# A change to a kernel

A Trainium2 kernel in Tile for eight cores. Each change is traced through the code before it is run; then its result is given, and at the end why.

## The inputs

From the reference program:

~~~python
D_MODEL = 1024
BATCH = 1
SEQ = 512
DEPTH = 2
HEAD_DIM = 64
A_Q_HEADS = 8
A_KV_HEADS = 2
A_GROUP = A_Q_HEADS // A_KV_HEADS
A_WINDOW = 128
A_BLOCK = 128
B_HEADS = 8
GRID_W = 64
NA_KH = 8
NA_KW = 16
RET_HEADS = 8
RET_DK = D_MODEL // RET_HEADS
RET_DV = 2 * D_MODEL // RET_HEADS
RET_CHUNK = 128
D_FF = 4 * D_MODEL
N_EVEN = (DEPTH + 1) // 2
N_ODD = DEPTH // 2
EVEN_SPLITS = (A_Q_HEADS * HEAD_DIM, A_KV_HEADS * HEAD_DIM, A_KV_HEADS * HEAD_DIM,
               B_HEADS * HEAD_DIM, B_HEADS * HEAD_DIM, B_HEADS * HEAD_DIM)
EVEN_IN = sum(EVEN_SPLITS)
EVEN_MIX = (A_Q_HEADS + B_HEADS) * HEAD_DIM
ODD_SPLITS = (RET_HEADS * RET_DK, RET_HEADS * RET_DK, RET_HEADS * RET_DV, RET_HEADS * RET_DV)
ODD_IN = sum(ODD_SPLITS)
ODD_MIX = RET_HEADS * RET_DV
RMS_EPS = 1e-6
GN_EPS = 1e-5
kernel_name = 'hybrid_swa_natten_retention_encoder'
_drawn_inputs = setup_float32
def setup_float32(seed: int = 0) -> dict:
    key = jax.random.key(0)
    ks = jax.random.split(key, 20)
    f32 = jnp.float32
    def nrm(k, shape, scale):
        return jax.random.normal(k, shape, f32) * scale
    def gain(k, shape):
        return 1.0 + 0.02 * jax.random.normal(k, shape, f32)
    hr = jnp.arange(RET_HEADS, dtype=f32)
    gamma = 1.0 - 2.0 ** (-5.0 - hr)
    base_logit = jnp.log(gamma) - jnp.log1p(-gamma)
    return {
        'x': nrm(ks[0], (BATCH, SEQ, D_MODEL), 1.0),
        'attn_norm_e': gain(ks[1], (N_EVEN, D_MODEL)),
        'w_in_e': nrm(ks[2], (N_EVEN, D_MODEL, EVEN_IN), D_MODEL ** -0.5),
        'q_norm_a': gain(ks[3], (N_EVEN, HEAD_DIM)),
        'k_norm_a': gain(ks[4], (N_EVEN, HEAD_DIM)),
        'sink_a': nrm(ks[5], (N_EVEN, A_Q_HEADS), 0.5),
        'q_norm_b': gain(ks[6], (N_EVEN, HEAD_DIM)),
        'k_norm_b': gain(ks[7], (N_EVEN, HEAD_DIM)),
        'rpb_b': nrm(ks[8], (N_EVEN, B_HEADS, 2 * NA_KH - 1, 2 * NA_KW - 1), 0.02),
        'w_out_e': nrm(ks[9], (N_EVEN, EVEN_MIX, D_MODEL), EVEN_MIX ** -0.5),
        'ret_norm_o': gain(ks[10], (N_ODD, D_MODEL)),
        'w_in_o': nrm(ks[11], (N_ODD, D_MODEL, ODD_IN), D_MODEL ** -0.5),
        'decay_fwd_o': base_logit[None] + nrm(ks[12], (N_ODD, RET_HEADS), 0.05),
        'decay_bwd_o': base_logit[None] + nrm(ks[13], (N_ODD, RET_HEADS), 0.05),
        'ret_gn_o': gain(ks[14], (N_ODD, ODD_MIX)),
        'w_out_o': nrm(ks[15], (N_ODD, ODD_MIX, D_MODEL), ODD_MIX ** -0.5),
        'mlp_norm': gain(ks[16], (DEPTH, D_MODEL)),
        'w_mlp_in': nrm(ks[17], (DEPTH, D_MODEL, D_FF), D_MODEL ** -0.5),
        'w_mlp_out': nrm(ks[18], (DEPTH, D_FF, D_MODEL), D_FF ** -0.5),
    }
def setup_float32(seed=0):
    import zlib
    import numpy as np
    out = dict(_drawn_inputs(seed))
    spreads = {}
    factors = {'attn_norm_e': 6.672,
     'q_norm_a': 8.0,
     'k_norm_a': 8.0,
     'sink_a': 8.0,
     'q_norm_b': 8.0,
     'k_norm_b': 8.0,
     'rpb_b': 8.0,
     'ret_norm_o': 3.334,
     'ret_gn_o': 22.415,
     'mlp_norm': 7.427}
    for name, (base, spread) in spreads.items():
        noise = np.random.default_rng([zlib.crc32(name.encode()), seed]).standard_normal(out[name].shape)
        drawn = base * np.exp(spread * noise) if base else spread * noise
        out[name] = __import__('jax').numpy.asarray(drawn.astype(out[name].dtype))
    for name, factor in factors.items():
        out[name] = (out[name] * factor).astype(out[name].dtype)
    return out
def setup_inputs():
    return {k: jnp.asarray(v).astype(jnp.bfloat16) for k, v in setup_float32(0).items()}
~~~

## The kernel

This version passes the check below.

~~~python
import math
import ml_dtypes
import numpy as np
import concourse.bass as bass
from concourse import mybir
BF = mybir.dt.bfloat16
FH = mybir.dt.float16
F32 = mybir.dt.float32
AF = mybir.ActivationFunctionType
OP = mybir.AluOpType
AX = mybir.AxisListType
GROUP = [list(range(8))]
NEG = -1e30
def input_shard_spec():
    c = ("core_a", "core_b", "hbm")
    return {
        "sink_a": (None, c),
        "rpb_b": (None, c, None, None),
        "decay_fwd_o": (None, c),
        "decay_bwd_o": (None, c),
        "ret_gn_o": (None, c),
        "w_mlp_in": (None, None, c),
        "w_mlp_out": (None, c, None),
        "w_out_o": (None, c, None),
    }
def _tables():
    p = np.arange(128)[:, None]
    rel = np.arange(384)[None, :] - 128 - p
    alibi = np.stack([np.where(np.abs(rel) <= 128, -(2.0 ** -(h + 1)) * np.abs(rel), NEG) for h in range(8)])
    cl = (127 - np.arange(128)) % 16
    masks = []
    for t, w0 in enumerate((0, 8, 24, 32)):
        c = 16 * t + cl
        cs = np.clip(c - 8, 0, 48)
        kc = w0 + np.arange(32)
        ok = (kc[None] >= cs[:, None]) & (kc[None] < cs[:, None] + 16)
        masks.append(np.broadcast_to(np.where(ok, 0.0, NEG)[:, None, :], (128, 8, 32)))
    masks = np.stack(masks, 1).reshape(128, 1024)
    return alibi.astype(ml_dtypes.bfloat16), masks.astype(ml_dtypes.bfloat16)
W0 = (0, 8, 24, 32)
WOFF = (16, 8, 8, 0)
def kernel(tc, ins, outs):
    nc = tc.nc
    alibi_np, masks_np = _tables()
    alibi_d = nc.inline_tensor(alibi_np, name="alibi_d")
    masks_d = nc.inline_tensor(masks_np, name="masks_d")
    rp_d = nc.dram_tensor("rp_scratch", [15, 16, 48], BF)
    x = ins["x"][0]
    out = outs[0][0]
    def after(dma, ins):
        info = mybir.DependencyInfo(mybir.DependencyClass.Sync, mybir.DependencyReason.DATA)
        tc.add_manual_dep(dma.ins, ins.ins.name, info, reason="pace the weight loads")
    sb = tc.sbuf_pool(name="sb", bufs=1)
    wk = tc.sbuf_pool(name="wk", bufs=2)
    pmm = tc.psum_pool(name="pmm", bufs=4)
    ptp = tc.psum_pool(name="ptp", bufs=2)
    pac = tc.psum_pool(name="pac", bufs=2)
    with sb as sb, wk as wk, pmm as pmm, ptp as ptp, pac as pac:
        T = lambda shape, dt, name: sb.tile(shape, dt, name=name)
        early_ctx = tc.sbuf_pool(name="early", bufs=1)
        early = early_ctx.__enter__()
        TE = lambda shape, dt, name: early.tile(shape, dt, name=name)
        mm = lambda: pmm.tile([128, 512], F32, name="mm")
        acc512 = lambda: pac.tile([128, 512], F32, name="ac")
        acc_tile = lambda: acc512()[:, 0:256].rearrange("p (k t) -> p k t", t=32)
        V, S, P, G = nc.vector, nc.scalar, nc.tensor, nc.gpsimd
        act = S.activation
        xs = TE([128, 4, 1024], BF, "xs")
        def load_x(n, eng):
            eng.dma_start(out=xs[:, n, :], in_=x[n * 128:(n + 1) * 128, :])
        load_x(0, nc.sync)
        load_x(2, nc.sync)
        load_x(3, nc.sync)
        gsA = T([8, 128], BF, "gsA")
        gsQ = T([2, 128], BF, "gsQ")
        gsB = T([26, 128], BF, "gsB")
        rps = T([15, 64], BF, "rps")
        scal = T([128, 3], BF, "scal")
        fold = lambda nm: ins[nm].rearrange("o (k p) -> (o k) p", p=128)
        V.memset(rps[:], 0.0)
        S.dma_start(out=gsA[:], in_=fold("attn_norm_e"))
        load_x(1, S)
        S.preload_act_table_set("natural_log_exp_and_others")
        sq128 = lambda dt, nm: T([128, 128], dt, nm)
        ident, flip, blk, o1024, o256, identh = (sq128(FH if nm == "identh" else BF, nm)[:] for nm in ("ident", "flip", "blk", "o1024", "o256", "identh"))
        idi = TE([128, 2, 128], F32, "idi")
        G.iota(idi[:, 0], [[1, 128]], base=0, channel_multiplier=-1, allow_small_or_imprecise_dtypes=True)
        G.iota(idi[:, 1], [[1, 128]], base=-127, channel_multiplier=1, allow_small_or_imprecise_dtypes=True)
        pid = nc.sync.partition_id()
        G.dma_start(out=rps[:, 16:47], in_=ins["rpb_b"][0, 0])
        for r0, a, b in ((0, "q_norm_a", "q_norm_b"), (1, "k_norm_a", "k_norm_b")):
            G.dma_start(out=gsQ[r0:r0 + 1, 0:64], in_=ins[a][:, :])
            G.dma_start(out=gsQ[r0:r0 + 1, 64:128], in_=ins[b][:, :])
        kA = TE([128, 512], FH, "kA")
        kB = TE([128, 512], FH, "kB")
        vA = TE([128, 4, 128], BF, "vA")
        vB = TE([128, 8, 128], BF, "vB")
        G.memset(kA[64:128, :], 0.0)
        G.memset(kB[0:64, :], 0.0)
        G.memset(vA[:, :, 64:128], 0.0)
        G.memset(vB[:, :, 0:64], 0.0)
        wrp = TE([128, 8, 48], BF, "wrp")
        base = rp_d[:, :, :]
        win = TE([128, 8, 384], BF, "win")
        w_in = ins["w_in_e"][0].rearrange("(k p) n -> p k n", p=128)
        kv = (pid >> 2) * 64
        def load_win(c):
            for i, off in list(enumerate((pid * 64, 768 + pid * 64, 512 + kv, 1280 + pid * 64, 640 + kv, 1792 + pid * 64)))[2 * c:2 * c + 2]:
                nc.sync.dma_start(out=win[:, :, i * 64:(i + 1) * 64], in_=w_in[:, :, bass.ds(off, 64)])
        load_win(0)
        rwin = bass.AP(rps[:].tensor, rps[:].offset, [rps[:].ap[0], [1, 16], [1, 48]])
        nc.sync.dma_start(out=rp_d[:, :, :], in_=rwin)
        load_win(1)
        load_win(2)
        ali = TE([128, 384], BF, "ali")
        nc.sync.dma_start(out=ali[:], in_=alibi_d[bass.ds(pid, 1), :, :].rearrange("o p n -> (o p) n"))
        nc.sync.dma_start(out=scal[:, 0:1], in_=ins["sink_a"][0:1, 0:1].partition_broadcast(128))
        msk = TE([128, 4, 8, 32], BF, "msk")
        nc.sync.dma_start(out=msk[:], in_=masks_d[:, :].rearrange("p (t r c) -> p t r c", t=4, r=8))
        src = bass.AP(base.tensor, 0, [[48, 128], [768, 8], [1, 48]])
        wrp_dma = nc.sync.dma_start(out=wrp[:], in_=src)
        xo = TE([64, 1024], BF, "xo")
        nc.sync.dma_start(out=xo[:], in_=x[bass.ds(pid * 64, 64), :])
        for i, nm in ((1, "decay_fwd_o"), (2, "decay_bwd_o")):
            nc.sync.dma_start(out=scal[:, i:i + 1], in_=ins[nm][0:1, 0:1].partition_broadcast(128))
        for r0, nr, nm in ((0, 8, "ret_norm_o"), (8, 16, "mlp_norm"), (24, 2, "ret_gn_o")):
            nc.sync.dma_start(out=gsB[r0:r0 + nr, :], in_=fold(nm))
        wo = T([128, 8, 1024], BF, "wo")
        w_oe = ins["w_out_e"][0].rearrange("(g r p) n -> g p r n", g=2, p=64)
        for g in range(2):
            dma = nc.sync.dma_start(out=wo[g * 64:(g + 1) * 64, :, :], in_=w_oe[g])
            after(dma, wrp_dma)
        w1, w2 = [None, None], [None, None]
        def load_mlp(l, w12):
            w1v = w12[:, 0:4, :].rearrange("p a (b n) -> p (a b) n", n=512)
            w2v = w12[:, 4:8, :]
            w1[l] = w1v
            w2[l] = w2v
            s1 = ins["w_mlp_in"][l].rearrange("(k p) n -> p k n", p=128)
            s2 = ins["w_mlp_out"][l].rearrange("(k p) n -> p k n", p=128)
            return [
                *(nc.sync.dma_start(out=w1v[:, 4 * i:4 * i + 4], in_=s1[:, 4 * i:4 * i + 4]) for i in range(2)),
                *(nc.sync.dma_start(out=w2v[:, 2 * i:2 * i + 2], in_=s2[:, 2 * i:2 * i + 2]) for i in range(2)),
            ]
        load_mlp(0, sb.tile([128, 8, 1024], BF, name="w12a", tag="w12a"))
        wio_b = T([128, 8, 768], BF, "wio")
        w_io = ins["w_in_o"][0].rearrange("(k p) n -> p k n", p=128)
        woo = T([128, 2, 1024], BF, "woo")
        def load_wio(c0, n, off):
            return nc.sync.dma_start(out=wio_b[:, :, c0:c0 + n], in_=w_io[:, :, bass.ds(off, n)])
        load_wio(0, 128, pid * 128)
        load_wio(128, 128, 1024 + pid * 128)
        load0 = [
            load_wio(256, 256, 2048 + pid * 256),
            load_wio(512, 256, 4096 + pid * 256),
            nc.sync.dma_start(out=woo[:], in_=ins["w_out_o"][0].rearrange("(c p) n -> p c n", p=128)),
        ]
        part = [T([128, 8, 8, 32], BF, f"part{h}") for h in range(2)]
        prec = [T([128, 8, 8, 32], BF, f"prec{h}") for h in range(2)]
        oa = [T([128, 8, 32], BF, f"oa{h}") for h in range(2)]
        orc = [T([128, 8, 32], BF, f"orc{h}") for h in range(2)]
        o2 = [T([128, 2, 256], BF, f"o2{h}") for h in range(2)]
        xg = [[T([128, 8, 32], FH if a == 1 else BF, f"xg{a}{h}") for h in range(2)] for a in range(2)]
        xga = [[T([128, 8, 8, 32], FH if a == 1 else BF, f"xga{a}{h}") for h in range(2)] for a in range(2)]
        fo = T([64, 1024], BF, "fo")
        class Ctx:
            pass
        C = Ctx()
        def open_cc(shared):
            C.ctx = tc.collective(replica_groups=GROUP, shared_outs=shared, sems=16)
            C.cc = C.ctx.__enter__()
            C.sems = list(C.cc.sems)
        def close_cc():
            C.ctx.__exit__(None, None, None)
        open_cc([s[:] for s in (*prec, *orc, *xga[0], *xga[1])])
        def a2a(dst, src, pat):
            s = C.sems.pop(0)
            inc = C.cc.remote_dma_broadcast_einops(dst, src, remote_sem=s, rearrange=pat)
            C.cc.wait_inc(s, inc, acquire=[dst])
        def gather(dst, src, pat):
            s = C.sems.pop(0)
            inc = C.cc.remote_dma_broadcast_einops(dst, src, remote_sem=s, repeat=pat)
            C.cc.wait_inc(s, inc, acquire=[dst])
        order_ctx = tc.manual_schedule(engines={mybir.EngineType.PE, mybir.EngineType.DVE, mybir.EngineType.Activation})
        order_ctx.__enter__()
        eps6 = T([128, 1], F32, "eps6")
        V.memset(eps6[:], 1e-6)
        V.tensor_scalar(ident, idi[:, 0], 0.0, None, op0=OP.is_equal)
        V.tensor_scalar(identh, idi[:, 0], 0.0, None, op0=OP.is_equal)
        V.tensor_scalar(flip, idi[:, 1], 0.0, None, op0=OP.is_equal)
        V.memset(o1024, 1.0 / 1024)
        V.memset(o256, 1.0 / 256)
        one = T([128, 128], BF, "one")[:]
        V.memset(one, 1.0)
        V.memset(blk, 0.0)
        for i in (0, 64):
            V.memset(blk[i:i + 64, i:i + 64], 1.0 / 64)
        eps5 = T([128, 1], F32, "eps5")
        V.memset(eps5[:], 1e-5)
        c80 = T([128, 1], F32, "c80")
        V.memset(c80[:], 80.0)
        lnk = T([128, 1], F32, "lnk")
        V.memset(lnk[:], -0.5 * math.log(128.0))
        gcA = T([128, 8], F32, "gcA")
        gcQ = T([128, 2], F32, "gcQ")
        gq = T([128, 1], F32, "gq")
        gk = gcQ[:, 1:2]
        gcol = T([128, 26], F32, "gcol")
        def gains(stage, n, dst, mul=1.0):
            gps = ptp.tile([128, 64], BF, name="tp")
            P.transpose(gps[:, 0:n], stage[:], ident[0:n, 0:n])
            V.tensor_scalar(dst[:], gps[:, 0:n], mul, None, op0=OP.mult)
        xT = TE([128, 8, 512], FH, "xT")
        ss = T([128, 4], F32, "ss")
        rs = T([128, 4], F32, "rs")
        E = T([128, 4], F32, "E")
        Eb = T([128, 4], BF, "Eb")
        El = T([128, 4], F32, "El")
        dE = TE([128, 2, 4, 128], BF, "dE")
        gA = gcA[:].unsqueeze(2).to_broadcast([128, 8, 128])
        def x_sq(n):
            junk = wk.tile([128, 1024], BF, name="junk", bufs=1)
            act(junk[:], xs[:, n, :], AF.Square, accum_out=ss[:, n:n + 1])
        def x_eps(hh):
            ns = slice(2 * hh, 2 * hh + 2)
            V.tensor_scalar(E[:, ns], ss[:, ns], 1e-6 / 1024 / 256, 1e-12 / 256, op0=OP.mult, op1=OP.add)
            V.tensor_copy(Eb[:, ns], E[:, ns])
            V.tensor_tensor(El[:, ns], E[:, ns], Eb[:, ns], OP.subtract)
            for n in (2 * hh, 2 * hh + 1):
                V.tensor_scalar(dE[:, 0, n, :], ident, E[:, n:n + 1], None, op0=OP.mult)
                V.tensor_scalar(dE[:, 1, n, :], ident, El[:, n:n + 1], None, op0=OP.mult)
        def e_bcast(ps, n, stop):
            for i in range(2):
                P.matmul(ps, one, dE[:, i, n, :], start=i == 0, stop=stop and i == 1, skip_group_check=True)
        qT = TE([128, 512], FH, "qT")
        vT = TE([128, 512], BF, "vT")
        hs = lambda hh: slice(256 * hh, 256 * hh + 256)
        pq = [[mm()[:, 0:256] for _ in range(2)] for _ in range(2)]
        sqs, rqs = {}, {}
        def MM(b, hh):
            for k in range(8):
                P.matmul(pq[b][hh], win[:, k, b * 128:(b + 1) * 128], xT[:, k, hs(hh)], start=k == 0, stop=k == 7, skip_group_check=True)
        def SQ(b, hh):
            sqs[b, hh] = wk.tile([128, 256], BF, name="qsq")
            act(sqs[b, hh][:], pq[b][hh], AF.Square)
        def SS(b, hh):
            ms = ptp.tile([128, 256], F32, name="tp")
            for c in range(2):
                e_bcast(ms[:, 128 * c:128 * c + 128], 2 * hh + c, False)
            P.matmul(ms[:], blk, sqs[b, hh][:], start=False, stop=True, skip_group_check=True)
            rqs[b, hh] = (wk.tile([128, 256], F32, name="rq", bufs=4), ms)
        def LE(b, hh):
            rq, ms = rqs[b, hh]
            act(rq[:], ms[:], AF.Ln)
            act(rq[:], rq[:], AF.Exp, scale=-0.5)
        def F(hh, dst, b, r0, r1, g):
            V.scalar_tensor_tensor(dst[r0:r1, hs(hh)], pq[b][hh][r0:r1, :], g[r0:r1, :], rqs[b, hh][0][r0:r1, :], OP.mult, OP.mult)
        FQ = lambda hh: F(hh, qT, 0, 0, 128, gq)
        FA = lambda hh: F(hh, kA, 1, 0, 64, gk)
        FB = lambda hh: F(hh, kB, 1, 64, 128, gk)
        vps = acc512()
        def warm(n, ps=None):
            ps = mm()[:, 0:128] if ps is None else ps[:, 0:128]
            for _ in range(n):
                P.matmul(ps, ident, flip, start=True, stop=True)
        sk, lam, l1 = (T([128, 2], F32, nm) for nm in ("sk", "lam", "l1"))
        nlb = T([128, 1], F32, "nlb")
        def decay1():
            V.tensor_copy(sk[:], scal[:, 1:3])
            V.scalar_tensor_tensor(l1[:], sk[:], -1.0, sk[:], OP.mult, OP.max)
            V.tensor_scalar(lam[:], sk[:], 0.0, None, op0=OP.min)
            act(l1[:], l1[:], AF.Exp, scale=-1.0)
            act(l1[:], l1[:], AF.Ln, bias=1.0)
        def decay2():
            V.tensor_tensor(lam[:], lam[:], l1[:], OP.subtract)
            V.tensor_scalar(nlb[:], lam[:, 1:2], -1.0, None, op0=OP.mult)
        def MV(hh, k0, k1):
            for k in range(k0, k1):
                P.matmul(vps[:, hs(hh)], win[:, k, 256:384], xT[:, k, hs(hh)], start=k == 0, stop=k == 7, skip_group_check=True)
        tps = {}
        def x_t(n):
            tp = tps[n] = ptp.tile([128, 8, 128], BF, name="tp")
            for k in range(8):
                P.transpose(tp[:, k, :], xs[:, n, k * 128:(k + 1) * 128], ident)
        def x_evac(n):
            xc = xT[:, :, n * 128:(n + 1) * 128]
            V.tensor_tensor(xc, tps[n][:], gA, OP.mult)
        rsb = TE([128, 512], F32, "rsb")
        def RSB():
            ps = acc512()
            for n in range(4):
                e_bcast(ps[:, 128 * n:128 * n + 128], n, True)
            act(rsb[:], ps[:], AF.Ln, scale=1e6)
            act(rsb[:], rsb[:], AF.Exp, scale=-0.5)
        x_t(0)
        gains(gsA, 8, gcA, 1.0 / 16)
        x_sq(0)
        x_sq(1)
        x_sq(2)
        x_sq(3)
        wps = acc512()
        warm(2, wps)
        x_evac(0)
        x_t(1)
        warm(2, wps)
        x_evac(1)
        x_t(2)
        warm(2, wps)
        x_eps(0)
        x_evac(2)
        x_t(3)
        warm(4, wps)
        x_evac(3)
        x_eps(1)
        MM(0, 0)
        SQ(0, 0)
        MM(0, 1)
        gains(gsQ, 2, gcQ)
        V.tensor_scalar(gq[:], gcQ[:, 0:1], 0.125, None, op0=OP.mult)
        SS(0, 0)
        LE(0, 0)
        SQ(0, 1)
        MM(1, 0)
        FQ(0)
        SS(0, 1)
        SQ(1, 0)
        LE(0, 1)
        MM(1, 1)
        SS(1, 0)
        FQ(1)
        LE(1, 0)
        SQ(1, 1)
        FA(0)
        SS(1, 1)
        LE(1, 1)
        RSB()
        qB = TE([128, 4, 8, 16], FH, "qB")
        G.tensor_copy(qB[:], qT[:].rearrange("p (r t c) -> p t r c", t=4, c=16))
        kBr = kB[:].rearrange("p (r c) -> p r c", c=64)
        acc = [acc_tile() for _ in range(2)]
        started = [False, False]
        tiles = []
        for n in range(4):
            lo, hi = max(0, n - 1), min(4, n + 2)
            N = (hi - lo) * 128
            c0 = (lo - (n - 1)) * 128
            tiles.append(dict(A=True, n=n, lo=lo, N=N, q=qT[:, n * 128:(n + 1) * 128], k=kA[:, lo * 128:hi * 128], bias=[(ident, ali[:, c0:c0 + N])]))
        for t in range(4):
            G.tensor_tensor(msk[:, t], wrp[:, :, WOFF[t]:WOFF[t] + 32], msk[:, t], OP.add)
            bias = [(flip, msk[:, t].rearrange("p r c -> p (r c)"))]
            tiles.append(dict(A=False, t=t, N=256, q=qB[:, t].rearrange("p r c -> p (r c)"), k=kBr[:, :, W0[t]:W0[t] + 32], bias=bias))
        def scores(d):
            N = d["N"]
            n1 = N + 1 if d["A"] else N
            sc = d["sc"] = mm()[:, 0:n1]
            P.matmul(sc[:, 0:N], d["q"], d["k"], start=True, stop=False, skip_group_check=True)
            for perm, b in d["bias"]:
                P.matmul(sc[:, 0:N], perm, b, start=False, stop=False, skip_group_check=True)
            if d["A"]:
                P.matmul(sc[:, N:n1], ident, scal[:, 0:1], start=False, stop=True, skip_group_check=True)
        def soft(d):
            n1 = d["sc"].shape[-1]
            negm = wk.tile([128, 1], F32, name="negm")
            V.tensor_reduce(negm[:], d["sc"], AX.X, OP.max, negate=True)
            d["p"] = wk.tile([128, 400], FH, name="p", bufs=3)
            d["sm"] = wk.tile([128, 1], F32, name="sm")
            act(d["p"][:, 0:n1], d["sc"], AF.Exp, bias=negm[:], accum_out=d["sm"][:])
        def norm_t(d):
            ri = wk.tile([128, 1], F32, name="ri")
            V.reciprocal(ri[:], d["sm"][:])
            dg = wk.tile([128, 128], FH, name="dg")
            V.tensor_scalar(dg[:], identh, ri[:], None, op0=OP.mult)
            J = d["N"] // 128
            tp = d["tp"] = ptp.tile([128, 3, 128], F32, name="tp")
            for j in range(J):
                P.matmul(tp[:, j, :], d["p"][:, j * 128:(j + 1) * 128], dg[:], start=True, stop=True)
        def evac(d, i):
            J = d["N"] // 128
            tp = d["tp"]
            d["pT"] = wk.tile([128, 3, 128], FH, name="pT", bufs=3)
            act(d["pT"][:, 0:J, :], tp[:, 0:J, :], AF.Copy)
        def pv1(h, lhsT, rhs, outap):
            P.matmul(outap, lhsT, rhs, start=not started[h], stop=False, skip_group_check=True)
            started[h] = True
        def pv(d):
            pT = d["pT"]
            if d["A"]:
                n = d["n"]
                for j in range(d["N"] // 128):
                    for h in range(2):
                        pv1(h, vA[:, d["lo"] + j, :], pT[:, j, :].rearrange("p (r c) -> p r c", c=64)[:, :, h * 32:(h + 1) * 32], acc[h][:, 2 * n:2 * n + 2, :])
            else:
                t = d["t"]
                h = t // 2
                for j in range(2):
                    pv1(h, vB[:, t * 2 + j, :], pT[:, j, :], acc[h][:, :, 16 * (t % 2):16 * (t % 2) + 16])
                if t % 2 == 1:
                    V.tensor_copy(oa[h][:], acc[h][:])
                    a2a(orc[h][:], oa[h][:], "R p S f -> S p R f")
        vW = TE([128, 4, 8, 32], BF, "vW")
        di = T([128, 25, 32], F32, "di")
        def extra(i):
            if i == -2:
                MV(0, 0, 8)
            elif i == -1:
                MV(1, 0, 8)
            elif i == 0:
                V.tensor_tensor(vT[:], vps[:], rsb[:], OP.mult)
                vTr = vT[:].rearrange("p (r c) -> p r c", c=64)
                for t in range(4):
                    G.tensor_copy(vW[:, t], vTr[:, :, W0[t]:W0[t] + 32])
                for a in range(4):
                    G.iota(di[a * 32:(a + 1) * 32], [[32, 25], [1, 32]], base=-(64 * a + 288), channel_multiplier=-1, allow_small_or_imprecise_dtypes=True)
                tp = pmm.tile([128, 8, 128], BF, name="vtp", tag="mm")
                for n in range(4):
                    P.transpose(tp[:, n, :], vT[:, n * 128:(n + 1) * 128], ident)
                V.tensor_copy(vA[:, :, 0:64], tp[:, 0:4, 0:64])
            elif i == 2:
                tp = tpv[0] = pmm.tile([128, 8, 128], BF, name="vtp", tag="mm")
                for t in range(4):
                    for hf in range(2):
                        P.transpose(tp[:, t * 2 + hf, :], vW[:, t, 4 * hf:4 * hf + 4, :].rearrange("p r c -> p (r c)"), ident)
            elif i == 3:
                V.tensor_copy(vB[:, :, 64:128], tpv[0][:, :, 64:128])
            elif i == 6:
                gains(gsB, 26, gcol)
                xrp = ptp.tile([128, 8, 64], BF, name="tp")
                for k in range(8):
                    P.transpose(xrp[:, k, :], xo[:, k * 128:(k + 1) * 128], ident[0:64, 0:64])
                act(xr0[:], xrp[:], AF.Copy)
        tpv = [None]
        xr0 = T([128, 8, 64], BF, "xr0")
        for i in range(-3, 10):
            if i == -3:
                scores(tiles[0])
                FA(1)
                continue
            if i + 3 < 8:
                scores(tiles[i + 3])
            if 0 <= i + 1 < 8:
                soft(tiles[i + 1])
            if i == -1:
                FB(1)
            extra(i)
            if i == -1:
                FB(0)
            if 0 <= i < 8:
                norm_t(tiles[i])
            if 0 <= i - 1 < 8:
                evac(tiles[i - 1], i - 1)
            if 0 <= i - 2 < 8:
                pv(tiles[i - 2])
            if i == 5:
                decay1()
        dmat = T([128, 25, 32], BF, "dmat")
        fl = lambda t: t[:].rearrange("p w c -> p (w c)")
        e1 = xs[:].rearrange("p n d -> p (n d)").bitcast(F32)[:, 0:800]
        decay2()
        V.tensor_scalar(e1, fl(di), nlb[:], None, op0=OP.mult)
        V.scalar_tensor_tensor(fl(di), fl(di), lam[:, 0:1], e1, OP.mult, OP.min)
        act(fl(dmat), fl(di), AF.Exp, bias=lnk[:])
        warm(10)
        early_ctx.__exit__(None, None, None)
        late_ctx = tc.sbuf_pool(name="late", bufs=1, reuse_waits="tile")
        late = late_ctx.__enter__()
        w12l = late.tile([128, 8, 1024], BF, name="w12l")
        load1 = load_mlp(1, w12l)
        prec2 = [late.tile([128, 8, 8, 32], BF, name=f"prec2{h}") for h in range(2)]
        xga2 = [late.tile([128, 8, 8, 32], BF, name=f"xga2{h}") for h in range(2)]
        def gb(c0, n=8):
            return gcol[:, c0:c0 + n].unsqueeze(2).to_broadcast([128, n, 32])
        def sqmm(sq):
            ms = ptp.tile([128, 32], F32, name="tp")
            for k in range(8):
                P.matmul(ms[:], o1024, sq[:, k, :], start=k == 0, stop=k == 7)
            ln = wk.tile([128, 32], F32, name="ln")
            act(ln[:], ms[:], AF.Ln, bias=eps6[:])
            return ln
        def rb(r, n=8):
            return r[:].unsqueeze(1).to_broadcast([128, n, 32])
        def r2_of(sq, nm):
            ln = sqmm(sq)
            r2 = T([128, 32], F32, nm)
            act(r2[:], ln[:], AF.Exp, scale=-1.0)
            return r2
        def square(src):
            sq = wk.tile([128, 8, 32], BF, name="osq")
            act(sq[:], src, AF.Square)
            return sq
        marks = {}
        def mlp_in(l, h, X, f, hb):
            ps = mm()[:, 0:256]
            for k in range(8):
                marks[l, h, f] = P.matmul(ps, w1[l][:, k, f * 128:(f + 1) * 128], X[:, :, k, :], start=k == 0, stop=k == 7)
            r = wk.tile([128, 256], F32, name="relu")
            act(r[:], ps, AF.Relu)
            V.tensor_tensor(hb[:, f, :], r[:], r[:], OP.mult)
        def put(h, m, ps, on_act=None):
            dst = part[h][:, :, m, :]
            src = ps.rearrange("p (s t) -> p s t", t=32)
            if m % 2 if on_act is None else on_act:
                act(dst, src, AF.Copy)
            else:
                V.tensor_copy(dst, src)
        def mlp_out(l, h, hb, m):
            ps = mm()[:, 0:256]
            for f in range(4):
                P.matmul(ps, w2[l][:, f, m * 128:(m + 1) * 128], hb[:, f, :], start=f == 0, stop=f == 3)
            put(h, m, ps)
        A2 = "R p S m t -> S p R m t"
        def send(h, m0, m1, pr):
            a2a(pr[h][:, :, m0:m1, :], part[h][:, :, m0:m1, :], A2)
        def part_sum(pr, m0, m1, ps, first=True):
            for r in range(8):
                P.matmul(ps[:, m0:m1, :].rearrange("p k t -> p (k t)"), ident, pr[:, r, m0:m1, :].rearrange("p k t -> p (k t)"), start=first and r == 0, stop=r == 7, skip_group_check=True)
        x1, r2a, x1sq = [None, None], [None, None], [None, None]
        for h in range(2):
            ps = acc_tile()
            P.matmul(ps[:], ident, xr0[:, :, h * 32:(h + 1) * 32], start=True, stop=False, skip_group_check=True)
            for m in range(8):
                for r in range(8):
                    P.matmul(ps[:, m, :], wo[:, r, m * 128:(m + 1) * 128], orc[h][:, r, :], start=False, stop=r == 7, skip_group_check=True)
            V.tensor_tensor(xg[0][h][:], ps, gb(8), OP.mult)
            gather(xga[0][h][:], xg[0][h][:], "R p k t -> S p R k t")
            x1[h] = T([128, 8, 32], F32, f"x1_{h}")
            sq = square(ps[:])
            act(x1[h][:], ps[:], AF.Copy)
            x1sq[h] = sq
        warm(8)
        x2 = [None, None]
        x2sq = [None, None]
        x2s = [None, None]
        def res_mlp(h, xin, r2, pr, nm, sqr):
            xo_ = T([128, 8, 32], F32, nm)
            t1 = wk.tile([128, 8, 32], F32, name="t1")
            sq = wk.tile([128, 8, 32], BF, name="osq")
            pss = [acc_tile() for _ in range(2)]
            for j in range(2):
                part_sum(pr[h], 4 * j, 4 * j + 4, pss[j])
            for j in range(2):
                js = slice(4 * j, 4 * j + 4)
                V.tensor_tensor(t1[:, js], pss[j][:, js], rb(r2, 4), OP.mult)
                V.tensor_tensor(xo_[:, js], t1[:, js], xin[:, js], OP.add)
                act(sq[:, js], xo_[:, js], AF.Square)
            return xo_, sq
        def odd_x2(h):
            x2[h], x2sq[h] = res_mlp(h, x1[h], r2a[h], prec, f"x2_{h}", True)
        def odd_send(h):
            ln = sqmm(x2sq[h])
            r1 = wk.tile([128, 32], F32, name="r1")
            act(r1[:], ln[:], AF.Exp, scale=-0.5)
            t2 = wk.tile([128, 8, 32], F32, name="t2")
            V.tensor_tensor(t2[:], x2[h][:], gb(0), OP.mult)
            V.tensor_tensor(xg[1][h][:], t2[:], rb(r1), OP.mult)
            xhi, xlo = (T([128, 8, 32], BF, f"x{nm}{h}") for nm in ("hi", "lo"))
            G.tensor_copy(xhi[:], x2[h][:])
            G.tensor_tensor(xlo[:], x2[h][:], xhi[:], OP.subtract)
            x2s[h] = (xhi, xlo)
            gather(xga[1][h][:], xg[1][h][:], "R p k t -> S p R k t")
        qo = T([128, 2, 256], BF, "qo")
        ko = T([128, 4, 128], BF, "ko")
        vo = T([128, 4, 256], BF, "vo")
        sg = T([128, 2, 2, 256], BF, "sg")
        Xc = [None, None]
        def odd_copy(h):
            Xc[h] = wk.tile([128, 8, 8, 32], FH, name="Xc", bufs=1)
            for j in range(2):
                rs_ = slice(4 * j, 4 * j + 4)
                V.tensor_copy(Xc[h][:, :, rs_], xga[1][h][:, rs_].rearrange("p r k t -> p k r t"))
        def odd_qk(h, bs=(0, 1)):
            X = xga[1][h]
            for b in bs:
                ps = mm()[:, 0:256]
                for k in range(8):
                    P.matmul(ps, wio_b[:, k, b * 128:(b + 1) * 128], X[:, :, k, :], start=k == 0, stop=k == 7)
                dst = qo[:, h, :] if b == 0 else ko[:, 2 * h:2 * h + 2, :].rearrange("p a t -> p (a t)")
                if (h, b) == (1, 1):
                    V.tensor_copy(dst, ps)
                else:
                    act(dst, ps, AF.Copy)
        def odd_v(h, js=(0, 1)):
            for j in js:
                ps = mm()[:, 0:256]
                for k in range(8):
                    P.matmul(ps, Xc[h][:, k, 4 * j:4 * j + 4, :].rearrange("p r t -> p (r t)"), wio_b[:, k, 256:512], start=k == 0, stop=k == 7)
                vj = wk.tile([128, 256], BF, name="vj")
                nm = wk.tile([128, 1], F32, name="nm")
                act(vj[:], ps, AF.Copy, scale=-1.0 / 256, accum_out=nm[:])
                V.tensor_scalar(vo[:, 2 * h + j, :], ps, nm[:], None, op0=OP.add)
        gps, sig = {}, {}
        def odd_g(h, bs):
            X = xga[1][h]
            if 0 in bs:
                gps[h] = mm()[:].rearrange("p (b t) -> p b t", b=2)
            for b in bs:
                for k in range(8):
                    P.matmul(gps[h][:, b, :], wio_b[:, k, 512 + b * 128:640 + b * 128], X[:, :, k, :], start=k == 0, stop=k == 7, skip_group_check=True)
        def silu(h, bs=slice(0, 2), steps=range(4)):
            if h not in sig:
                sig[h] = wk.tile([128, 2, 256], F32, name="sige")
            e = sig[h][:, bs]
            for s in steps:
                if s == 0:
                    act(e, gps[h][:, bs], AF.Relu, bias=c80[:])
                elif s == 1:
                    act(e, e, AF.Exp, scale=-1.0, bias=c80[:])
                elif s == 2:
                    act(e, e, AF.Ln, bias=1.0)
                else:
                    act(e, e, AF.Exp, scale=-1.0)
        def silu_gate(h, bs=(0, 1)):
            e = sig[h]
            for b in bs:
                V.scalar_tensor_tensor(sg[:, b, h, :], gps[h][:, b, :], gcol[:, 24 + b:25 + b], e[:, b, :], OP.mult, OP.mult)
        hbs = {}
        def hb_tile(l, h):
            hbs[l, h] = wk.tile([128, 4, 256], BF, name="hb")
            return hbs[l, h]
        hb = hb_tile(0, 0)
        for f in range(4):
            mlp_in(0, 0, xga[0][0], f, hb)
        for m in range(8):
            mlp_out(0, 0, hb, m)
            if m == 0:
                r2a[0] = r2_of(x1sq[0], "r2_00")
            if m == 1:
                r2a[1] = r2_of(x1sq[1], "r2_01")
            if m % 4 == 3:
                send(0, m - 3, m + 1, prec)
        hb = hb_tile(0, 1)
        for f in range(4):
            mlp_in(0, 1, xga[0][1], f, hb)
            if f == 2:
                odd_x2(0)
        for m in range(8):
            mlp_out(0, 1, hb, m)
            if m == 1:
                odd_send(0)
            if m % 4 == 3:
                send(1, m - 3, m + 1, prec)
        aTs = [wk.tile([128, 4, 256], BF, name="aT") for _ in range(2)]
        def ret_scores(h, kts):
            aT = aTs[h]
            for kt in kts:
                ps = mm()[:, 0:256]
                P.matmul(ps, ko[:, kt, :], qo[:, h, :], start=True, stop=True)
                w0 = h - kt // 2 - 8 * (kt % 2) + 9
                V.tensor_tensor(aT[:, kt, :].rearrange("p (r c) -> p r c", c=32), ps.rearrange("p (r c) -> p r c", c=32), dmat[:, w0:w0 + 15:2, :], OP.mult)
        odd_qk(0)
        odd_copy(0)
        odd_x2(1)
        odd_v(0, (0,))
        odd_send(1)
        odd_v(0, (1,))
        odd_g(0, (0, 1))
        ret_scores(0, (0, 1))
        silu(0)
        odd_copy(1)
        odd_qk(1, (1,))
        odd_v(1, (0,))
        ret_scores(0, (2, 3))
        silu_gate(0)
        odd_v(1, (1,))
        odd_qk(1, (0,))
        fr = sb.tile([64, 8, 1024], BF, name="fr", tag="w12a")
        close_cc()
        open_cc([*(s[:] for s in (*prec2, *prec, *xga2)), fr[:]])
        ysg, ysq, yps = {}, {}, {}
        def ret_pv(h):
            ps = mm()[:].rearrange("p (b t) -> p b t", b=2)
            for b in range(2):
                for kt in range(4):
                    P.matmul(ps[:, b, :], vo[:, kt, b * 128:(b + 1) * 128], aTs[h][:, kt, :], start=kt == 0, stop=kt == 3, skip_group_check=True)
            ysq[h] = wk.tile([128, 2, 256], BF, name="ysq")
            act(ysq[h][:], ps, AF.Square)
            yps[h] = ps
            if h == 0:
                ret_gate(h)
        def ret_gate(h):
            ysg[h] = wk.tile([128, 2, 256], BF, name="ysg")
            V.tensor_tensor(ysg[h][:], yps[h], sg[:, :, h, :], OP.mult)
        def ret_norm(h, then=None):
            ms = ptp.tile([128, 256], F32, name="tp")
            for b in range(2):
                P.matmul(ms[:], o256, ysq[h][:, b, :], start=b == 0, stop=b == 1)
            rt = wk.tile([128, 256], F32, name="rt")
            act(rt[:], ms[:], AF.Ln, bias=eps5[:])
            act(rt[:], rt[:], AF.Exp, scale=-0.5)
            if then:
                then()
            for b in range(2):
                V.tensor_tensor(o2[h][:, b, :], ysg[h][:, b, :], rt[:], OP.mult)
        def odd_out(h, also=None):
            for m in range(8):
                ps = mm()[:, 0:256]
                for b in range(2):
                    P.matmul(ps, woo[:, b, m * 128:(m + 1) * 128], o2[h][:, b, :], start=b == 0, stop=b == 1)
                put(h, m, ps, m % 2 == 1 if h else m % 4 == 3)
                if also:
                    also(m)
                if m % 4 == 3:
                    send(h, m - 3, m + 1, prec2)
        x3, r2b, x3sq = [None, None], [None, None], [None, None]
        x3ps = {}
        def odd_x3(h, *pieces):
            pss = x3ps.setdefault(h, {})
            for j in pieces:
                pss[j] = acc_tile()
                js = slice(4 * j, 4 * j + 4)
                for i, part2 in enumerate(x2s[h]):
                    P.matmul(pss[j][:, js].rearrange("p k t -> p (k t)"), ident, part2[:, js].rearrange("p k t -> p (k t)"), start=i == 0, stop=False, skip_group_check=True)
                part_sum(prec2[h], 4 * j, 4 * j + 4, pss[j], False)
                V.tensor_tensor(xg[0][h][:, js], pss[j][:, js], gb(16 + 4 * j, 4), OP.mult)
                gather(xga2[h][:, :, js], xg[0][h][:, js], "R p k t -> S p R k t")
        def x3_save(h):
            pss = x3ps[h]
            x3[h] = T([128, 8, 32], F32, f"x3_{h}")
            x3sq[h] = wk.tile([128, 8, 32], BF, name="osq")
            for j in range(2):
                js = slice(4 * j, 4 * j + 4)
                act(x3sq[h][:, js], pss[j][:, js], AF.Square)
                V.tensor_copy(x3[h][:, js], pss[j][:, js])
        def also(m):
            if m % 2 == 0:
                silu(1, steps=(m // 2,))
            if m == 3:
                ret_scores(1, (2, 3))
        ret_pv(0)
        ret_scores(1, (0, 1))
        ret_norm(0)
        odd_g(1, (0, 1))
        odd_out(0, also)
        ret_pv(1)
        silu_gate(1)
        odd_x3(0, 0)
        ret_gate(1)
        ret_norm(1, lambda: odd_x3(0, 1))
        x3_save(0)
        odd_out(1)
        def finish_sum(h, m0, m1):
            ps = acc_tile() if m0 < 6 else mm()[:, 0:256].rearrange("p (k t) -> p k t", t=32)
            part_sum(prec[h], m0, m1, ps)
            return ps
        def finish(h, m0, m1, ps):
            n = m1 - m0
            t1 = wk.tile([128, 6, 32], F32, name="t1f")
            V.tensor_tensor(t1[:, 0:n], ps[:, m0:m1], rb(r2b[h], n), OP.mult)
            xb = wk.tile([128, 6, 32], BF, name="xb")
            V.tensor_tensor(xb[:, 0:n], t1[:, 0:n], x3[h][:, m0:m1], OP.add)
            return xb
        def finish_t(h, m0, m1, xb):
            ho = slice(32 * h, 32 * h + 32)
            n = m1 - m0
            cs = slice(128 * m0, 128 * m1)
            tp = ptp.tile([32, 6, 128], BF, name="tp")
            for k in range(n):
                P.transpose(tp[:, k, :], xb[:, k, :], ident)
            V.tensor_copy(fo[ho, cs], tp[:, 0:n].rearrange("p k f -> p (k f)"))
            gather(fr[ho, :, cs], fo[ho, cs], "R p f -> S p R f")
            nc.sync.dma_start(out=out.rearrange("(r h p) d -> h p r d", h=2, p=32)[h][:, :, cs], in_=fr[ho, :, cs])
        hb = hb_tile(1, 0)
        for f in range(4):
            mlp_in(1, 0, xga2[0], f, hb)
            if f == 3:
                odd_x3(1, 0, 1)
                x3_save(1)
        for m in range(8):
            mlp_out(1, 0, hb, m)
            if m == 1:
                r2b[0] = r2_of(x3sq[0], "r2_10")
            if m == 5:
                r2b[1] = r2_of(x3sq[1], "r2_11")
            if m % 4 == 3:
                send(0, m - 3, m + 1, prec)
        hb = hb_tile(1, 1)
        for f in range(4):
            mlp_in(1, 1, xga2[1], f, hb)
            if f == 1:
                ps0 = finish_sum(0, 0, 4)
            if f == 2:
                ps1 = finish_sum(0, 4, 8)
                xb0 = finish(0, 0, 4, ps0)
            if f == 3:
                xb1 = finish(0, 4, 8, ps1)
                finish_t(0, 0, 4, xb0)
        for m in range(8):
            mlp_out(1, 1, hb, m)
            if m == 1:
                finish_t(0, 4, 8, xb1)
            if m in (5, 7):
                send(1, {5: 0, 7: 6}[m], m + 1, prec)
        ps0 = finish_sum(1, 0, 6)
        ps1 = finish_sum(1, 6, 8)
        finish_t(1, 0, 6, finish(1, 0, 6, ps0))
        finish_t(1, 6, 8, finish(1, 6, 8, ps1))
        close_cc()
        order_ctx.__exit__(None, None, None)
        late_ctx.__exit__(None, None, None)
        for dma, at in zip((*load0, *load1), ((0, 0, 0), (0, 0, 1), (0, 0, 2), (0, 1, 0), (0, 1, 1), (0, 1, 2), (0, 1, 3))):
            after(dma, marks[at])
~~~

## The check

Each version is built for the chip and then run in the instruction-level simulator with its race detector on. The run must end, and the outputs must be finite and agree with the reference within bounds. A version can fail by a data race, a semaphore race, a deadlock, NaN or inf, wrong values, a read of memory that it has not written, or a refusal by the build. The simulator fills memory that was never written with NaN and refuses most reads of bytes that still belong to an earlier tile. Tile gives a tile its slot at its first write; tiles of one tag take their slots in the order in which the code first writes them, while other ready work may be reordered; a deadlock over slots is found when the kernel is built. The race detector takes semaphore waits and drains, with what follows from them, as order. Queue order serves between TensorE's matmuls and transposes, except in the row-tile case below; on another engine it does not order a compute instruction's write after an earlier compute instruction's read, whatever the distance. It also counts as data races, when nothing orders them, two engines on one PSUM bank and 32-partition quadrant, reads included; two matmuls from different row tiles of one tiling mode into one bank and quadrant; and two Pool instructions in which different Q7 cores both read or both write the same 16 partitions, the cores being counted from each operand's start partition. A wait on an engine's compute instruction covers its earlier compute instructions. Most reads of SBUF or PSUM bytes last written under another tensor's name are refused, padding included.

## Change 1, to the kernel above

~~~diff
--- before.py
+++ after.py
@@ -305,35 +305,29 @@
         warm(2, wps)
         x_evac(1)
         x_t(2)
-        warm(2, wps)
+        x_evac(2)
+        MM(0, 0)
+        x_t(3)
+        x_evac(3)
+        SQ(0, 0)
+        MM(1, 0)
         x_eps(0)
-        x_evac(2)
-        x_t(3)
-        warm(4, wps)
-        x_evac(3)
+        SQ(1, 0)
+        SS(0, 0)
+        LE(0, 0)
+        MM(0, 1)
         x_eps(1)
-        MM(0, 0)
-        SQ(0, 0)
-        MM(0, 1)
+        SS(1, 0)
         gains(gsQ, 2, gcQ)
         V.tensor_scalar(gq[:], gcQ[:, 0:1], 0.125, None, op0=OP.mult)
-        SS(0, 0)
-        LE(0, 0)
+        FQ(0)
+        LE(1, 0)
         SQ(0, 1)
-        MM(1, 0)
-        FQ(0)
+        FA(0)
+        MM(1, 1)
         SS(0, 1)
-        SQ(1, 0)
+        SQ(1, 1)
         LE(0, 1)
-        MM(1, 1)
-        SS(1, 0)
-        FQ(1)
-        LE(1, 0)
-        SQ(1, 1)
-        FA(0)
-        SS(1, 1)
-        LE(1, 1)
-        RSB()
         qB = TE([128, 4, 8, 16], FH, "qB")
         G.tensor_copy(qB[:], qT[:].rearrange("p (r t c) -> p t r c", t=4, c=16))
         kBr = kB[:].rearrange("p (r c) -> p r c", c=64)
@@ -374,10 +368,10 @@
             tp = d["tp"] = ptp.tile([128, 3, 128], F32, name="tp")
             for j in range(J):
                 P.matmul(tp[:, j, :], d["p"][:, j * 128:(j + 1) * 128], dg[:], start=True, stop=True)
-        def evac(d, i):
+        def evac(d):
             J = d["N"] // 128
             tp = d["tp"]
-            d["pT"] = wk.tile([128, 3, 128], FH, name="pT", bufs=3)
+            d["pT"] = wk.tile([128, 3, 128], FH, name="pT", bufs=5)
             act(d["pT"][:, 0:J, :], tp[:, 0:J, :], AF.Copy)
         def pv1(h, lhsT, rhs, outap):
             P.matmul(outap, lhsT, rhs, start=not started[h], stop=False, skip_group_check=True)
@@ -399,59 +393,91 @@
                     a2a(orc[h][:], oa[h][:], "R p S f -> S p R f")
         vW = TE([128, 4, 8, 32], BF, "vW")
         di = T([128, 25, 32], F32, "di")
-        def extra(i):
-            if i == -2:
-                MV(0, 0, 8)
-            elif i == -1:
-                MV(1, 0, 8)
-            elif i == 0:
-                V.tensor_tensor(vT[:], vps[:], rsb[:], OP.mult)
-                vTr = vT[:].rearrange("p (r c) -> p r c", c=64)
-                for t in range(4):
-                    G.tensor_copy(vW[:, t], vTr[:, :, W0[t]:W0[t] + 32])
-                for a in range(4):
-                    G.iota(di[a * 32:(a + 1) * 32], [[32, 25], [1, 32]], base=-(64 * a + 288), channel_multiplier=-1, allow_small_or_imprecise_dtypes=True)
-                tp = pmm.tile([128, 8, 128], BF, name="vtp", tag="mm")
-                for n in range(4):
-                    P.transpose(tp[:, n, :], vT[:, n * 128:(n + 1) * 128], ident)
-                V.tensor_copy(vA[:, :, 0:64], tp[:, 0:4, 0:64])
-            elif i == 2:
-                tp = tpv[0] = pmm.tile([128, 8, 128], BF, name="vtp", tag="mm")
-                for t in range(4):
-                    for hf in range(2):
-                        P.transpose(tp[:, t * 2 + hf, :], vW[:, t, 4 * hf:4 * hf + 4, :].rearrange("p r c -> p (r c)"), ident)
-            elif i == 3:
-                V.tensor_copy(vB[:, :, 64:128], tpv[0][:, :, 64:128])
-            elif i == 6:
-                gains(gsB, 26, gcol)
-                xrp = ptp.tile([128, 8, 64], BF, name="tp")
-                for k in range(8):
-                    P.transpose(xrp[:, k, :], xo[:, k * 128:(k + 1) * 128], ident[0:64, 0:64])
-                act(xr0[:], xrp[:], AF.Copy)
-        tpv = [None]
+        di = T([128, 25, 32], F32, "di")
         xr0 = T([128, 8, 64], BF, "xr0")
-        for i in range(-3, 10):
-            if i == -3:
-                scores(tiles[0])
-                FA(1)
-                continue
-            if i + 3 < 8:
-                scores(tiles[i + 3])
-            if 0 <= i + 1 < 8:
-                soft(tiles[i + 1])
-            if i == -1:
-                FB(1)
-            extra(i)
-            if i == -1:
-                FB(0)
-            if 0 <= i < 8:
-                norm_t(tiles[i])
-            if 0 <= i - 1 < 8:
-                evac(tiles[i - 1], i - 1)
-            if 0 <= i - 2 < 8:
-                pv(tiles[i - 2])
-            if i == 5:
-                decay1()
+        vt = {}
+        def v_evac():
+            V.tensor_tensor(vT[:], vps[:], rsb[:], OP.mult)
+            vTr = vT[:].rearrange("p (r c) -> p r c", c=64)
+            for t in range(4):
+                G.tensor_copy(vW[:, t], vTr[:, :, W0[t]:W0[t] + 32])
+            for a in range(4):
+                G.iota(di[a * 32:(a + 1) * 32], [[32, 25], [1, 32]], base=-(64 * a + 288), channel_multiplier=-1, allow_small_or_imprecise_dtypes=True)
+        def vA_t():
+            tp = pmm.tile([128, 8, 128], BF, name="vtp", tag="mm")
+            for n in range(4):
+                P.transpose(tp[:, n, :], vT[:, n * 128:(n + 1) * 128], ident)
+            V.tensor_copy(vA[:, :, 0:64], tp[:, 0:4, 0:64])
+        def vB_t():
+            tp = vt[1] = pmm.tile([128, 8, 128], BF, name="vtp", tag="mm")
+            for t in range(4):
+                for hf in range(2):
+                    P.transpose(tp[:, t * 2 + hf, :], vW[:, t, 4 * hf:4 * hf + 4, :].rearrange("p r c -> p (r c)"), ident)
+        def vB_evac():
+            V.tensor_copy(vB[:, :, 64:128], vt[1][:, :, 64:128])
+        def residual():
+            gains(gsB, 26, gcol)
+            xrp = ptp.tile([128, 8, 64], BF, name="tp")
+            for k in range(8):
+                P.transpose(xrp[:, k, :], xo[:, k * 128:(k + 1) * 128], ident[0:64, 0:64])
+            act(xr0[:], xrp[:], AF.Copy)
+        s_, f_, n_, e_, p_ = (lambda i, g=g: g(tiles[i]) for g in (scores, soft, norm_t, evac, pv))
+        s_(0)
+        MV(0, 0, 8)
+        SS(1, 1)
+        f_(0)
+        FQ(1)
+        FA(1)
+        LE(1, 1)
+        s_(1)
+        RSB()
+        FB(0)
+        FB(1)
+        f_(1)
+        s_(2)
+        MV(1, 0, 4)
+        n_(0)
+        f_(2)
+        s_(3)
+        MV(1, 4, 8)
+        e_(0)
+        n_(1)
+        v_evac()
+        f_(3)
+        s_(4)
+        e_(1)
+        n_(2)
+        vA_t()
+        f_(4)
+        s_(5)
+        e_(2)
+        n_(3)
+        p_(0)
+        f_(5)
+        s_(6)
+        e_(3)
+        n_(4)
+        vB_t()
+        p_(1)
+        f_(6)
+        vB_evac()
+        s_(7)
+        e_(4)
+        n_(5)
+        p_(2)
+        f_(7)
+        e_(5)
+        n_(6)
+        p_(3)
+        p_(4)
+        residual()
+        e_(6)
+        p_(5)
+        n_(7)
+        decay1()
+        e_(7)
+        p_(6)
+        p_(7)
         dmat = T([128, 25, 32], BF, "dmat")
         fl = lambda t: t[:].rearrange("p w c -> p (w c)")
         e1 = xs[:].rearrange("p n d -> p (n d)").bitcast(F32)[:, 0:800]
~~~

### Trace

1. The hunks, in order.
   - Hunk 1 reorders the prologue: `warm` calls on `wps` go (tag `ac`), and `MM`, `SQ`, `SS`, `LE`, `x_eps`, `FQ` and `FA` move. Calls `FQ(1)`, `SS(1, 1)`, `LE(1, 1)` and `RSB()` leave this block. Tags: `mm` (4 banks), `tp` (2), `ac` (2), `qsq` (2), `rq` (4).
   - Hunk 2: `evac` loses its index, and `pT` goes from 3 to 5 buffers (1536 bytes more per partition).
   - Hunk 3: `di` is created twice. `extra` becomes `v_evac`, `vA_t`, `vB_t`, `vB_evac` and `residual`. The loop becomes an explicit list that also holds `SS(1, 1)`, `FQ(1)`, `FA(1)`, `LE(1, 1)`, `RSB()`, `FB(0)` and `FB(1)`.
   - The `qB` lines between hunks 1 and 2 are unchanged text, but their neighbours moved.

2. Transposes and `xT`. `MM(0, 0)` and `MM(1, 0)` read columns 0:256, written by `x_evac(0)` and `x_evac(1)`. `MM(0, 1)` reads 256:512, after `x_evac(2)` and `x_evac(3)`. For tag `tp`, `x_t(3)` needs a bank of `x_t(1)` or `x_t(2)`, and both are evacuated earlier. This closes.

3. Does an `SS` run ahead of its `dE`? `SS(0, 0)` and `SS(1, 0)` read n = 0, 1 after `x_eps(0)`. `SS(0, 1)` reads n = 2, 3 after `x_eps(1)`. All four sums of squares are issued before either call. In tag `tp`, ms(0,0) is freed by `LE(0, 0)`, so `gains(gsQ, ...)` gets its bank; ms(1,0) is freed by `LE(1, 0)`, before `SS(0, 1)` has to wait on anything later. In tag `qsq`, `SQ(0, 1)` needs `SS(0, 0)` done and `SQ(1, 1)` needs `SS(1, 0)` done, both earlier. No cycle.

4. What does the `qB` copy read? The order after the change is:
   - `FQ(0)` writes `qT[:, 0:256]`;
   - later `LE(0, 1)`;
   - then `G.tensor_copy(qB[:], qT[:].rearrange("p (r t c) -> p t r c", t=4, c=16))`, over all 512 columns;
   - then `s_(0)`, `MV(0, 0, 8)`, `SS(1, 1)`, `f_(0)`, and only then `FQ(1)`, which writes `qT[:, 256:512]`.

   Before the change `FQ(1)` stood above the copy. Does anything else write columns 256:512 of `qT`? `qT = TE([128, 512], FH, "qT")` has no memset, and `F` is its only writer. Dependencies follow the traced order, so the later `FQ(1)` becomes a write after the copy's read, and is ordered behind it. The copy therefore reads 256 never-written columns in each partition on every schedule. In `qB[p, t, r, c]` these are rows r = 4..7. Tiles 4 to 7 use them as `d["q"]`, so the data is not dead: it enters half of the query rows of every neighbourhood tile.

5. `FA(1)` against `LE(1, 1)`. The list reads `SS(1, 1)`, `f_(0)`, `FQ(1)`, `FA(1)`, `LE(1, 1)`. `FA(1)` is `F(1, kA, 1, 0, 64, gk)`, whose last operand is `rqs[1, 1][0][0:64, :]`. That tile is created in `SS(1, 1)` by `wk.tile([128, 256], F32, name="rq", bufs=4)`, and its first write is `act(rq[:], ms[:], AF.Ln)` in `LE(1, 1)`, one call later. So `FA(1)` on Vector reads a tile with no writer before it, and none of its bytes are written under that name. A slot comes at the first write, so the tile does not even have one from a write at this point. `rq` has four buffers for four tiles, so no older tile supplies the bytes either. Whether the builder objects here or gives space and lets the read go on is not in the printed lines; in both cases it is a read before the write. `kA[0:64, 256:512]` would take the result, which tile 1 reads through `kA[:, 0:384]`.

6. `FQ(1)` itself reads `rqs[0, 1]`, written by `LE(0, 1)`, and `pq[0][1]`, written by `MM(0, 1)`. Good. `FB(0)` and `FB(1)` come after `LE(1, 1)` and before `s_(4)`. Good. `s_(0)` needs `kA` columns 0:256 from `FA(0)`, and `qT` 0:128 from `FQ(0)`. Good.

7. Tag `mm` and a deadlock. Four `pq` tiles fill the banks. `s_(0)` needs one: `pq[0][0]` ends with `FQ(0)`, earlier. `s_(1)` takes the bank of `pq[0][1]`, whose last reader `FQ(1)` is earlier. `s_(2)` has sc0 freed by `f_(0)`, and `FB(0)` and `FB(1)` free the last two `pq` banks. In the middle, at `vA_t()`, only sc4 is unread, so banks are free. `vB_t()` is followed by `vB_evac()` before `s_(7)`. No cycle among these slots, apart from the unresolved `rq` read of step 5.

8. Tag `ac`: `wps`, `vps`, the `RSB` tile, `acc[0]`, `acc[1]`. `RSB` takes the bank of `wps`. `p_(0)` first writes both `acc` tiles after `RSB`'s ACT read and after `v_evac` has read `vps`. `MV(1, 0, 4)` starts its group once `MV(0, 0, 8)` is complete, and the second part has no start, so the group adds correctly under the `has_written` rule of the Trainium skill's PSUM page.

9. Other slots. `p` (3): `f_(3)` needs `n_(0)`, earlier. `sm` (2): `f_(2)` needs `n_(0)`, earlier, and `f_(7)` needs `n_(5)`, earlier. `tp`: `n_(2)` needs `e_(0)`; in `residual()` the gains bank is freed by its Vector read, so `xrp` has a bank while n6's bank waits for `e_(6)`; `n_(7)` follows `e_(6)`. `pT` (5): at most four are live at `e_(3)`. These close.

10. The doubled `di`. The first tile of that name is never written and so takes no slot; the second is written by the iotas in `v_evac()` and read after `decay2()`. It closes, as does `gcol`, written in `residual()` before any use. `rsb` is written by `RSB()` before `v_evac()`.

11. Weighing. Two reads come before their writes on any schedule: the Pool copy of `qT[:, 256:512]` ahead of `FQ(1)`, and `FA(1)`'s read of `rq` for (1, 1) ahead of `LE(1, 1)`. They are not races, since traced dependencies order the writes after the reads. Both concern memory never written, met at or before the first score tiles; NaN in the output would be the later symptom. A refusal or cycle at build over the slotless `rq` tile is the main rival. The forecast is a failure as a read of unwritten memory.

Verdict before the run: it reads memory that it has not written, or goes out of bounds (chance of passing: 2 in 100).

### Result

The version read memory that it had not written, or went out of bounds.

~~~text
concourse.bass_interp.WorkerFailure: Worker process crashed during simulation: 1 (exit code 1), 2 (exit code 1), 3 (exit code 1), 4 (exit code 1), 5 (exit code 1), 6 (exit code 1), 7 (exit code 1), 8 (exit code 1)
Worker 1 raised RuntimeError: Attempt to read data for sbuf tensor qT_239 (id: 66) accessed memory that's partially uninitialized
(The other workers' errors are in this exception's `raised`, and on stderr.)
~~~

## Trying a fix

Step 4 found the reported fault: worker 1's `qT_239` (id 66), "partially uninitialized", is `qT`, with columns 256:512 read by the `qB` copy before `FQ(1)`. Step 5 found the same slip: `FA(1)` before `LE(1, 1)`. Each reader must follow its writer; moving the readers keeps `FQ(1)` late.

~~~diff
--- before.py
+++ after.py
@@ -330,5 +330,4 @@
         LE(0, 1)
         qB = TE([128, 4, 8, 16], FH, "qB")
-        G.tensor_copy(qB[:], qT[:].rearrange("p (r t c) -> p t r c", t=4, c=16))
         kBr = kB[:].rearrange("p (r c) -> p r c", c=64)
         acc = [acc_tile() for _ in range(2)]
@@ -428,6 +427,7 @@
         f_(0)
         FQ(1)
+        G.tensor_copy(qB[:], qT[:].rearrange("p (r t c) -> p t r c", t=4, c=16))
+        LE(1, 1)
         FA(1)
-        LE(1, 1)
         s_(1)
         RSB()
~~~

The copy now follows both `FQ` calls and precedes `s_(4)`, the first reader of `qB`; `FA(1)` follows `LE(1, 1)` and precedes `s_(1)`. No tile or byte is added. For a slot cycle, `LE(1, 1)` needs only `SS(1, 1)`, already issued, and `s_(1)` can take the bank freed by `f_(0)` or `FQ(1)`. The failing version already built, doubled `di` included. A fault hidden behind the early crash remains the main risk, but the later reads and slots trace cleanly. Chance of passing: 90 in 100.

The patched version passed the check.

The run confirms the two moves together and builds without a slot cycle; neither was tested alone, and the patched version was not run on a chip. The patch cures the reads, giving up only the early copy and `FA(1)` ahead of `LE(1, 1)`. Moving `FQ(1)` above the copy would also serve for `qB`, but `FA(1)` would still have to follow `LE(1, 1)`. "`LE(1, 1)` needs only `SS(1, 1)`" is false: the manual ACT order also keeps it behind the `Exp` of `f_(0)`.

## Why change 1 failed

Dependencies follow the order in which the code is traced, so a write traced after a read is held behind it, and no wait can supply the data. This rule comes from the code and the message together. Before the change both `FQ` calls stood above the copy, and `LE(1, 1)` above `FA(1)`. The second fault falls under the same rule. No message reports it, since the run stopped at `qT`; it is read from the code.

A chip would be harmed (not run): the copy would take stale SBUF bytes as queries for tiles 4 to 7, half of each tile's query rows, and the attention result would be wrong.

The trace in hindsight. The forecast was right, and by the right cause: step 4 decided it. Step 5 found a second fault, which the patched version no longer has. The first result settles the doubt that step 5 left over the builder: the program was built and simulated, so the unwritten `rq` tile caused no refusal and no cycle at build.

To carry over. When a reordering moves a writer or a reader of a tile, find every reader of the bytes concerned, unchanged lines between the hunks included, and check that all the bytes each one reads are written earlier in traced order. A tile with several partial writers needs this for each part that is read.
